# A change to a kernel

A Trainium2 kernel in raw Bass for eight cores. Each change is traced through the code before it is run; then its result is given, and at the end why.

## The inputs

From the reference program:

~~~python
D_MODEL = 2048
BATCH = 2
SEQ = 4096
DEPTH = 1
ROPE_THETA = 500000.0
EPS = 1e-6
A_GROUPS = 8
A_GROUP_DIM = 128
A_WIDTH = A_GROUPS * A_GROUP_DIM
CHUNK = 128
B_HEADS = 8
B_KV_HEADS = 2
B_HEAD_DIM = 128
B_WIDTH = B_HEADS * B_HEAD_DIM
IDX_HEADS = 16
IDX_DIM = 64
TOPK_MAX = 256
Q_BLOCK = 128
M_HEADS = 4
M_HEAD_DIM = 256
M_WIDTH = M_HEADS * M_HEAD_DIM
MEM_LEN = 256
SPLIT_SIZES = (
    A_WIDTH, A_WIDTH, A_WIDTH,
    B_WIDTH, B_KV_HEADS * B_HEAD_DIM, B_KV_HEADS * B_HEAD_DIM,
    B_WIDTH,
    IDX_HEADS * IDX_DIM, IDX_DIM, IDX_HEADS,
    M_WIDTH, M_WIDTH,
    D_MODEL, D_MODEL, D_MODEL,
)
D_IN = sum(SPLIT_SIZES)
SPLIT_OFFSETS = tuple(int(o) for o in np.cumsum(SPLIT_SIZES)[:-1])
def setup_inputs(seed: int = 0) -> dict:
    key = jax.random.key(seed)
    ks = jax.random.split(key, 24)
    f32 = jnp.float32
    nrm = lambda k, shape, scale: jax.random.normal(k, shape, f32) * scale
    L = DEPTH
    return {
        'x': jax.random.normal(ks[0], (BATCH, SEQ, D_MODEL), f32),
        'mem': jax.random.normal(ks[1], (BATCH, MEM_LEN, D_MODEL), f32),
        'positions': jnp.arange(SEQ, dtype=jnp.int32)[None, :]
                     + jax.random.randint(ks[2], (BATCH, 1), 0, 1024, dtype=jnp.int32),
        'norm_gain': 1.0 + nrm(ks[3], (L, D_MODEL), 0.01),
        'w_in': nrm(ks[4], (L, D_MODEL, D_IN), D_MODEL ** -0.5),
        'gmlp_ln_gain': 1.0 + nrm(ks[5], (L, A_WIDTH), 0.01),
        'gmlp_ln_bias': nrm(ks[6], (L, A_WIDTH), 0.01),
        'spatial_w': nrm(ks[7], (L, A_GROUPS, CHUNK, CHUNK), CHUNK ** -0.5),
        'spatial_b': 1.0 + nrm(ks[8], (L, A_GROUPS, CHUNK), 0.1),
        'w_branch_a': nrm(ks[9], (L, A_WIDTH, D_MODEL), A_WIDTH ** -0.5),
        'q_norm_gain': 1.0 + nrm(ks[10], (L, B_HEAD_DIM), 0.01),
        'k_norm_gain': 1.0 + nrm(ks[11], (L, B_HEAD_DIM), 0.01),
        'idx_k_ln_gain': 1.0 + nrm(ks[12], (L, IDX_DIM), 0.01),
        'idx_k_ln_bias': nrm(ks[13], (L, IDX_DIM), 0.01),
        'w_branch_b': nrm(ks[14], (L, B_WIDTH, D_MODEL), B_WIDTH ** -0.5),
        'mem_norm_gain': 1.0 + nrm(ks[15], (L, D_MODEL), 0.01),
        'w_mem_kv': nrm(ks[16], (L, D_MODEL, 2 * M_WIDTH), D_MODEL ** -0.5),
        'mem_q_norm_gain': 1.0 + nrm(ks[17], (L, M_HEAD_DIM), 0.01),
        'mem_k_norm_gain': 1.0 + nrm(ks[18], (L, M_HEAD_DIM), 0.01),
        'w_branch_m': nrm(ks[19], (L, M_WIDTH, D_MODEL), M_WIDTH ** -0.5),
        'w_out': nrm(ks[20], (L, D_MODEL, D_MODEL), D_MODEL ** -0.5),
    }
~~~

## The kernel

This version passes the check below. Parts that the changes do not touch are left out, as marked.

~~~python
import numpy as np
import concourse.bass as bass
import concourse.mybir as mybir
from concourse.bass_utils import run_bass_kernel_spmd
F32 = mybir.dt.float32
BF16 = mybir.dt.bfloat16
I32 = mybir.dt.int32
AF = mybir.ActivationFunctionType
ALU = mybir.AluOpType
AX = mybir.AxisListType
D = 2048
SEQ = 4096
NB = 8
NOWN = NB * 128
# ... lines 15 to 31 left out
class Signal:
    def __init__(self, nc, name, table, counted, step=1):
        self.sem = nc.alloc_semaphore(name)
        self.table = table
# ... lines 36 to 38 left out
    def mark(self, *event):
        self.n += self.step
        self.table[event] = self.n
        return self.sem
    def at(self, *event):
        return self.sem, self.table[event] if self.counted else self.table.get(event, 1)
class Banks:
# ... lines 46 to 50 left out
    def take(self, name, drained, bank=None):
        if bank is None:
            bank = self.i % self.n
            self.i += 1
        before, self.tenant[bank] = self.tenant[bank], drained
        self.where[name] = bank
        return bank, before
    def of(self, name):
        return self.where.get(name, 0)
class Mem:
# ... lines 61 to 63 left out
    def tile(self, name, free, dtype):
        free = list(free)
        size = int(np.prod(free)) * (2 if dtype == BF16 else 4)
        off = self.top
        self.top += (size + 31) // 32 * 32
        assert self.top <= SBUF_HI, f"{name}: {self.top} > {SBUF_HI}"
        t = self.nc.alloc_sbuf_tensor_at(name, [128, int(np.prod(free))], dtype, offset=off)
        ap = t[:, :]
        if len(free) == 2:
            ap = ap.rearrange("p (a b) -> p a b", a=free[0], b=free[1])
        elif len(free) == 3:
            ap = ap.rearrange("p (a b c) -> p a b c", a=free[0], b=free[1], c=free[2])
        return ap
class Prog:
    def __init__(self, nc, table, where, counted):
        self.nc = nc
        self.table = table
        self.counted = counted
        self.banks = Banks(where)
        self.PE = self.counter("pe_done")
        self.ACT = self.counter("act_done")
        self.DVE = self.counter("dve_done")
        self.POOL = self.counter("pool_done")
# ... lines 87 to 94 left out
        self.CM = self.counter("mask_in", 16)
# ... lines 96 to 100 left out
    def counter(self, name, step=1):
        return Signal(self.nc, name, self.table.setdefault(name, {}), self.counted, step)
    def declare(self):
        def di(name, shape, dt=F32):
            return self.nc.dram_tensor(name, list(shape), dt, kind="ExternalInput").ap()
# ... lines 106 to 125 left out
        self.y = self.nc.dram_tensor("y", [NOWN, D], F32, kind="ExternalOutput").ap()
    def plan(self):
        m = self.m = Mem(self.nc)
        self.psum = self.nc.alloc_psum_tensor("ps", [128, 8, 512], F32)
        self.ident = m.tile("ident", [128], BF16)
        self.ones = m.tile("ones", [128], BF16)
# ... lines 132 to 134 left out
        self.iwf = m.tile("iwf", [NB, 16], F32)
        self.cmnegb = m.tile("cmnegb", [512], BF16)
# ... lines 137 to 140 left out
        self.Vt = m.tile("Vt", [32, 256], BF16)
# ... lines 142 to 145 left out
        self.BT = m.tile("BT", [8, NOWN], BF16)
# ... lines 147 to 152 left out
        self.Sb = [m.tile("S0", [SEQ], F32)]
        b1e_top = m.top
        self.diag = [m.tile(f"diag{i}", [16, 128], BF16) for i in range(2)]
        self.negmT = m.tile("negmT", [32, 128], BF16)
        self.Sb.append(m.tile("S1", [SEQ], F32))
        m.top = b1e_top
        self.zb = [m.tile(f"zb{i}", [512], BF16) for i in range(4)]
        m.top = wbase
        self.relu = [m.tile(f"relu{i}", [512], BF16) for i in range(4)]
        self.Pb = [m.tile(f"P{i}", [512], BF16) for i in range(4)]
# ... lines 163 to 168 stand in the diff
        self.x = [m.tile(f"x{i}", [D], F32) for i in range(4)]
        assert m.top == s_top
        m.top = bt_top
        self.hTt = [m.tile(f"hTt{i}", [16, 128], BF16) for i in range(3)]
        self.kn = [m.tile(f"kn{i}", [4, 256], BF16) for i in range(2)]
        assert m.top == wbase
        m.top = s_top
        xs_top = m.top
        self.xs = [m.tile(f"xs{i}", [D], BF16) for i in range(3)]
        self.gain = m.tile("gain", [D], F32)
# ... lines 179 to 222 left out
        self.vln = m.tile("vln", [NB, 1024], BF16)
# ... lines 224 to 246 left out
    def bank(self, b):
        return self.psum[:, b, :]
    def bank_bf(self, b):
        return self.psum[:, b, :].bitcast(BF16)
# ... lines 251 to 255 left out
    def act_rows(self, e, site, bufs, t, dst, dst_free=None):
# ... lines 257 to 264 left out
        e.activation(out=sm[:, 1:2], in_=sm[:, 0:1], func=AF.Sqrt, bias=self.col(C_EPS), scale=1.0 / D).then_inc(self.ACT.mark(site, "sd", t), 1)
# ... lines 266 to 268 left out
        pb = self.bank_bf(self.banks.of((site, "tr", t, 0)))
        e.activation(out=dst[:, 0:8, :], in_=pb.rearrange("p (c t) -> p c t", c=8), func=AF.Copy).then_inc(self.ACT.mark(site, "hT", t), 1)
    def dve_rows(self, e, site, bufs, t, dst, dst_free=None):
        sm = bufs["small"][t % 4]
        e.wait_ge(*self.ACT.at(site, "sd", t))
        e.reciprocal(out=sm[:, 2:3], in_=sm[:, 1:2]).then_inc(self.DVE.mark(site, "rstd", t), 1)
# ... lines 275 to 278 left out
        e.scalar_tensor_tensor(out=bufs["xs"][t % 2], in0=bufs["x"][t % 2], scalar=sm[:, 2:3], in1=bufs["g"], op0=ALU.mult, op1=ALU.mult).then_inc(self.DVE.mark(site, "xs", t), 1)
# ... lines 280 to 282 left out
        pb = self.bank_bf(self.banks.of((site, "tr", t, 1)))
        e.tensor_copy(out=dst[:, 8:16, :], in_=pb.rearrange("p (c t) -> p c t", c=8)).then_inc(self.DVE.mark(site, "hT", t), 1)
    def pe_rows(self, e, site, bufs, t):
        e.wait_ge(*self.DVE.at(site, "xs", t))
        for half in range(2):
# ... lines 288 to 290 left out
            pb = self.bank_bf(b)
# ... lines 292 to 295 left out
    def pe_proj(self, e, name, drained, lhs, rhs, n=512, kc=16):
        b, before = self.banks.take(name, drained)
# ... lines 298 to 307 left out
    def pool_const(self, e):
        e.memset(self.identf, 0.0).then_inc(self.POOL.mark("const", 0), 1)
        e.wait_ge(*self.POOL.at("const", 0))
        e.affine_select(out=self.identf, in_=self.identf, pattern=[[-1, 128]], compare_op=ALU.not_equal, fill=1.0, base=0, channel_multiplier=1).then_inc(self.POOL.mark("const", 1), 1)
    def sp_const(self, e):
        e.dma_start(out=self.rows, in_=self.rows_d).then_inc(self.CONST.mark("rows"), 16)
        e.dma_start(out=self.cols, in_=self.cols_d).then_inc(self.CONST.mark("cols"), 16)
        e.dma_start(out=self.pow2, in_=self.pow2_d).then_inc(self.CONST.mark("all"), 16)
    def dve_const(self, e):
        e.memset(self.ones, 1.0).then_inc(self.DVE.mark("const", 0), 1)
        e.wait_ge(*self.POOL.at("const", 1))
        e.tensor_copy(out=self.ident, in_=self.identf).then_inc(self.DVE.mark("const", "all"), 1)
# ... lines 320 to 340 left out
    def pe_tr(self, e, t):
        e.wait_ge(*self.DVE.at("k", "xs", t))
        for half in range(2):
# ... lines 344 to 346 left out
            pb = self.bank_bf(b)
# ... lines 348 to 367 left out
    def pe_ktr(self, e, g):
        b, before = self.banks.take(("k", "ktr", g), (self.DVE, "k", "kT", g))
# ... lines 370 to 372 left out
        pb = self.bank_bf(b)
# ... lines 374 to 377 left out
        b, before = self.banks.take(("k", "itr", g), (self.ACT, "k", "ikT", g))
# ... lines 379 to 381 left out
        pb = self.bank_bf(b)
# ... lines 383 to 394 left out
    def act_hT(self, e, t):
# ... lines 396 to 399 left out
        pb = self.bank_bf(self.banks.of(("k", "tr", t, 0)))
# ... lines 401 to 420 left out
    def act_ikT(self, e, g):
        e.wait_ge(*self.PE.at("k", "itr", g))
        pb = self.bank_bf(self.banks.of(("k", "itr", g)))
# ... lines 424 to 471 left out
        e.reciprocal(out=sm[:, 2:3], in_=sm[:, 1:2]).then_inc(self.DVE.mark("k", "rstd", t), 1)
# ... lines 473 to 476 left out
    def dve_hT(self, e, t):
# ... lines 478 to 481 left out
        pb = self.bank_bf(self.banks.of(("k", "tr", t, 1)))
# ... lines 483 to 492 left out
    def dve_keys(self, e, t):
# ... lines 494 to 497 left out
        e.reciprocal(out=ks[:, 5:8], in_=ks[:, 5:8]).then_inc(self.DVE.mark("k", "krs", t), 1)
        e.wait_ge(*self.DVE.at("k", "krs", t))
        if tt == 0 and g >= 2:
            e.wait_ge(*self.PE.at("k", "ktr", g - 2))
            e.wait_ge(*self.POOL.at("k", "ikd", g - 2))
        for h in range(2):
            e.scalar_tensor_tensor(out=self.kn[g % 2][:, tt, h * 128:(h + 1) * 128], in0=ps[:, h * 128:(h + 1) * 128], scalar=ks[:, 6 + h:7 + h], in1=self.row(R_GK), op0=ALU.mult, op1=ALU.mult).then_inc(self.DVE.mark("k", "kn", t, h), 1)
        e.tensor_scalar(out=self.ikc[g % 2][:, tt, :], in0=ps[:, 256:320], scalar1=ks[:, 0:1], scalar2=ks[:, 5:6], op0=ALU.subtract, op1=ALU.mult).then_inc(self.DVE.mark("k", "ikn", t), 1)
    def dve_kT(self, e, g):
        e.wait_ge(*self.PE.at("k", "ktr", g))
        pb = self.bank_bf(self.banks.of(("k", "ktr", g)))
        e.tensor_copy(out=self.kT[:, :, g * 512:(g + 1) * 512], in_=pb.rearrange("p (h s) -> p h s", h=2)).then_inc(self.DVE.mark("k", "kT", g), 1)
# ... lines 510 to 525 left out
    def pool_rope(self, e, ev, x1, x2, cos, sin, tmp, before):
        a, b, c, d = tmp
        if before is not None:
            e.wait_ge(*self.POOL.at(*before))
        e.tensor_tensor(out=a, in0=x1, in1=cos, op=ALU.mult).then_inc(self.POOL.mark(*ev, "r", 0), 1)
        e.tensor_tensor(out=b, in0=x2, in1=sin, op=ALU.mult).then_inc(self.POOL.mark(*ev, "r", 1), 1)
        e.tensor_tensor(out=c, in0=x2, in1=cos, op=ALU.mult).then_inc(self.POOL.mark(*ev, "r", 2), 1)
        e.tensor_tensor(out=d, in0=x1, in1=sin, op=ALU.mult).then_inc(self.POOL.mark(*ev, "r", 3), 1)
        e.wait_ge(*self.POOL.at(*ev, "r", 3))
        e.tensor_tensor(out=x1, in0=a, in1=b, op=ALU.subtract).then_inc(self.POOL.mark(*ev, "r", 4), 1)
        e.tensor_tensor(out=x2, in0=c, in1=d, op=ALU.add).then_inc(self.POOL.mark(*ev), 1)
    def pool_kv(self, e):
        e.wait_ge(*self.ACT.at("k", "trig", 1))
        e.wait_ge(*self.CONST.at("all"))
        for g in range(8):
# ... lines 541 to 543 left out
            e.tensor_tensor(out=ikc, in0=ikc, in1=self.row(R_GIK).unsqueeze(1).to_broadcast([128, 4, 64]), op=ALU.mult).then_inc(self.POOL.mark("k", "ikg", g), 1)
            e.wait_ge(*self.POOL.at("k", "ikg", g))
            e.tensor_tensor(out=ikc, in0=ikc, in1=self.row(R_BIK).unsqueeze(1).to_broadcast([128, 4, 64]), op=ALU.add).then_inc(self.POOL.mark("k", "ikb", g), 1)
            kn = self.kn[g % 2].rearrange("p t (h d) -> p t h d", h=2)
            cosk = self.cos24[:, ts, 0:16].unsqueeze(2).to_broadcast([128, 4, 2, 16])
            sink = self.sin24[:, ts, 0:16].unsqueeze(2).to_broadcast([128, 4, 2, 16])
# ... lines 550 to 553 left out
            e.wait_ge(*self.POOL.at("k", "irope", g))
            if g >= 1:
                e.wait_ge(*self.PE.at("k", "itr", g - 1))
            e.tensor_copy(out=self.ikd.rearrange("p t (y d) -> p t y d", y=2), in_=ikc.unsqueeze(2).to_broadcast([128, 4, 2, 64])).then_inc(self.POOL.mark("k", "ikd", g), 1)
# ... lines 558 to 576 left out
    def pe_qtr(self, e, u):
        b, before = self.banks.take(("q", "tr", u), (self.DVE, "q", "T", u) if u < 16 else (self.ACT, "q", "T", u))
        if before:
            e.wait_ge(*before[0].at(*before[1:]))
        e.wait_ge(*self.POOL.at("q", "rope", u))
        pb = self.bank_bf(b)
        for c in range(4):
            i = e.transpose(out=pb[:, c * 128:(c + 1) * 128], in_=self.qn[u % 4][:, c * 128:(c + 1) * 128], identity=self.ident)
        i.then_inc(self.PE.mark("q", "tr", u), 1)
    def act_q(self, e):
        for u in range(34):
            if u < 32:
                ch, i, qs = self.q_where(u)
                ps = self.bank(self.banks.of(("q", "raw", u)))
                e.wait_ge(*self.PE.at("q", "raw", u))
                if u < 16:
                    if u >= 4:
                        e.wait_ge(*self.PE.at("q", "tr", u - 4))
                    e.activation(out=self.qn[u % 4], in_=ps, func=AF.Copy).then_inc(self.ACT.mark("q", "n", u), 1)
                else:
# ... lines 597 to 599 left out
                    for h in range(4):
# ... lines 601 to 604 left out
                        e.activation(out=self.qsq, in_=ps[:, h * 128:(h + 1) * 128], func=AF.Square, scale=float(128 ** -0.5), accum_out=ss[:, h:h + 1]).then_inc(self.ACT.mark("q", "sq", u, h), 1)
                    e.wait_ge(*self.ACT.at("q", "sq", u, 3))
                    e.activation(out=ss[:, 4:8], in_=ss[:, 0:4], func=AF.Sqrt, bias=self.col(C_EPS), scale=1.0).then_inc(self.ACT.mark("q", "sd", u), 1)
# ... lines 608 to 611 left out
    def act_qT(self, e, u):
        ch, i, qs = self.q_where(u)
        e.wait_ge(*self.PE.at("q", "tr", u))
        pb = self.bank_bf(self.banks.of(("q", "tr", u)))
        e.activation(out=self.qT[:, 4 * (ch - 2):4 * (ch - 1), qs], in_=pb[:, 0:512].rearrange("p (c t) -> p c t", c=4), func=AF.Copy).then_inc(self.ACT.mark("q", "T", u), 1)
    def dve_q(self, e):
        e.tensor_scalar(out=self.gqs, in0=self.row(R_GQ), scalar1=float(128 ** -0.5), scalar2=None, op0=ALU.mult).then_inc(self.DVE.mark("gqs"), 1)
        for u in range(2, 34):
            if u == 2:
                self.dve_kT(e, 7)
            if 16 <= u < 32:
                ps = self.bank(self.banks.of(("q", "raw", u)))
                ss = self.qss[u % 2]
                e.wait_ge(*self.ACT.at("q", "sd", u))
                e.reciprocal(out=ss[:, 8:12], in_=ss[:, 4:8]).then_inc(self.DVE.mark("q", "rs", u), 1)
                e.wait_ge(*self.DVE.at("q", "rs", u))
# ... lines 628 to 630 left out
                for h in range(4):
                    e.scalar_tensor_tensor(out=self.qn[u % 4][:, h * 128:(h + 1) * 128], in0=ps[:, h * 128:(h + 1) * 128], scalar=ss[:, 8 + h:9 + h], in1=self.gqs, op0=ALU.mult, op1=ALU.mult).then_inc(self.DVE.mark("q", "n", u, h), 1)
            if u < 18:
                ch, i, qs = self.q_where(u - 2)
                e.wait_ge(*self.PE.at("q", "tr", u - 2))
                pb = self.bank_bf(self.banks.of(("q", "tr", u - 2)))
                e.tensor_copy(out=self.iqT[:, 4 * ch:4 * ch + 4, qs], in_=pb[:, 0:512].rearrange("p (c t) -> p c t", c=4)).then_inc(self.DVE.mark("q", "T", u - 2), 1)
    def pool_q(self, e):
        e.dma_start(out=self.cmnegb, in_=self.cmneg_d).then_inc(self.CM.mark("all"), 16)
        for u in range(32):
# ... lines 641 to 645 left out
                nh, hd, f0 = 8, 8, 16
            else:
                e.wait_ge(*self.DVE.at("q", "n", u, 3))
                nh, hd, f0 = 4, 16, 0
            qn = self.qn[u % 4].rearrange("p (h d) -> p h d", h=nh)
            cos = self.cos24[:, 4 * i, f0:f0 + hd].unsqueeze(1).to_broadcast([128, nh, hd])
            sin = self.sin24[:, 4 * i, f0:f0 + hd].unsqueeze(1).to_broadcast([128, nh, hd])
            tmp = [r[:, u % 2 * 64:u % 2 * 64 + 64].rearrange("p (h d) -> p h d", h=nh) for r in self.rt]
            self.pool_rope(e, ("q", "rope", u), qn[:, :, 0:hd], qn[:, :, hd:2 * hd], cos, sin, tmp, ("q", "rope", u - 2) if u >= 2 else ("k", "ikd", 7))
    def idx_steps(self, i):
# ... lines 656 to 708 stand in the diff
        hi0, lo0, mid, cnt, tmp, thr = (self.bis[:, j:j + 1] for j in range(6))
        DVE = self.DVE
        e.wait_ge(*self.ACT.at("S", i, i))
        e.tensor_reduce(out=hi0, in_=Sv, axis=AX.X, op=ALU.max).then_inc(DVE.mark("hi", i), 1)
        ls = slice(i * 512, (i + 1) * 512)
        e.tensor_scalar(out=self.lmin, in0=S[:, ls], scalar1=-1.0e29, scalar2=2.0e30, op0=ALU.is_lt, op1=ALU.mult).then_inc(DVE.mark("lm", i), 1)
        e.wait_ge(*DVE.at("lm", i))
        e.tensor_tensor(out=self.lmin, in0=self.lmin, in1=S[:, ls], op=ALU.add).then_inc(DVE.mark("lm2", i), 1)
        e.wait_ge(*DVE.at("lm2", i))
        e.tensor_reduce(out=lo0, in_=self.lmin, axis=AX.X, op=ALU.min).then_inc(DVE.mark("lo", i), 1)
        e.wait_ge(*DVE.at("lo", i))
        if i > 0:
            e.tensor_reduce(out=tmp, in_=S[:, 0:i * 512], axis=AX.X, op=ALU.min).then_inc(DVE.mark("lo2", i), 1)
# ... lines 722 to 724 left out
        e.tensor_tensor(out=tmp, in0=lo0, in1=lo0, op=ALU.mult).then_inc(DVE.mark("b1", i), 1)
        e.wait_ge(*DVE.at("b1", i))
        e.scalar_tensor_tensor(out=tmp, in0=hi0, scalar=hi0, in1=tmp, op0=ALU.mult, op1=ALU.add).then_inc(DVE.mark("b2", i), 1)
        e.wait_ge(*DVE.at("b2", i))
        e.tensor_scalar(out=tmp, in0=tmp, scalar1=1.0, scalar2=-1.0e-4, op0=ALU.add, op1=ALU.mult).then_inc(DVE.mark("b3", i), 1)
# ... lines 730 to 736 left out
        e.tensor_scalar(out=self.wtab, in0=self.pow2, scalar1=tmp, scalar2=None, op0=ALU.mult).then_inc(DVE.mark("b7", i), 1)
        e.wait_ge(*DVE.at("b7", i))
        e.tensor_tensor(out=mid, in0=lo0, in1=self.wtab[:, 0:1], op=ALU.add).then_inc(DVE.mark("mid", i, -1), 1)
        for k in range(NIT):
# ... lines 741 to 743 left out
            e.tensor_scalar(out=tmp, in0=cnt, scalar1=TOPK - 0.5, scalar2=self.wtab[:, k:k + 1], op0=ALU.is_ge, op1=ALU.mult).then_inc(DVE.mark("up", i, k), 1)
# ... lines 745 to 747 left out
        e.tensor_tensor(out=thr, in0=mid, in1=self.wtab[:, NIT:NIT + 1], op=ALU.subtract).then_inc(DVE.mark("thr", i), 1)
        e.wait_ge(*DVE.at("thr", i))
        nt = 4 * (i + 1)
        for c8 in range((nt + 7) // 8):
            n8 = min(8, nt - c8 * 8)
            if c8 > 0:
                e.wait_ge(*self.PE.at("mT", i, c8 - 1))
            e.tensor_scalar(out=self.negc[:, 0:n8 * 128], in0=S[:, c8 * 1024:c8 * 1024 + n8 * 128], scalar1=thr, scalar2=-30000.0, op0=ALU.is_lt, op1=ALU.mult).then_inc(DVE.mark("negc", i, c8), 1)
            e.wait_ge(*self.PE.at("mT", i, c8))
            if i >= 1 and c8 == 0:
# ... lines 758 to 837 stand in the diff
        return (n // 2 % 4 + n % 2) % 2 == 0
    def gate_sig(self, n):
        return self.DVE if self.gate_on_vector(n) else self.POOL
    def pe_gate(self, e, site, j0):
        for n in range(16):
            ch, c, hs = self.gate_where(n)
            j = j0 + ch
            if n % 8 == 0:
                e.wait_ge(*self.W[j % 2].at("w", j))
            wc = (c % 4) * 128
            self.pe_proj(e, (site, "z", n), (self.ACT, site, "z", n), lambda k: self.wbuf[j % 2][:, k, wc:wc + 128], lambda k: self.hT[:, k, hs])
    def act_gate(self, e, site, zb):
        for n in range(16):
# ... lines 851 to 853 left out
            e.activation(out=zb[n % 4], in_=self.bank(self.banks.of((site, "z", n))), func=AF.Silu).then_inc(self.ACT.mark(site, "z", n), 1)
    def dve_gate(self, e, site, zb, XT):
        for n in range(16):
            if self.gate_on_vector(n):
                ch, c, hs = self.gate_where(n)
                e.wait_ge(*self.ACT.at(site, "z", n))
                e.tensor_tensor(out=XT[:, c, hs], in0=XT[:, c, hs], in1=zb[n % 4], op=ALU.mult).then_inc(self.DVE.mark(site, "gated", n), 1)
    def pool_gate_unit(self, e, site, zb, XT, n):
        if not self.gate_on_vector(n):
            ch, c, hs = self.gate_where(n)
            e.wait_ge(*self.ACT.at(site, "z", n))
            e.tensor_tensor(out=XT[:, c, hs], in0=XT[:, c, hs], in1=zb[n % 4], op=ALU.mult).then_inc(self.POOL.mark(site, "gated", n), 1)
    def pool_gate_b(self, e):
        for j in (5, 6):
            self.pool_w(e, j, self.w_in, O_BZ + (j - 5) * 512, 512, None)
        for n in range(16):
            self.pool_gate_unit(e, "B", self.zb, self.BT, n)
# ... lines 871 to 882 left out
    def pe_mnorm(self, e, site, u, n):
        b, before = self.banks.take((site, "ss", u), (self.ACT, site, "ln", u))
        if before:
            e.wait_ge(*before[0].at(*before[1:]))
        for dc in range(2):
            e.wait_ge(*self.ACT.at(site, "sq", u, dc))
            i = e.matmul(self.bank(b)[:, 0:n], lhsT=self.ones, rhs=self.msq[2 * (u % 2) + dc][:, 0:n], start=(dc == 0), stop=(dc == 1))
        i.then_inc(self.PE.mark(site, "ss", u), 1)
    def act_mnorm(self, e, site, u, n):
        for dc in range(2):
# ... lines 893 to 895 left out
            elif site == "mq":
                e.wait_ge(*self.PE.at("km", "ss", u + 2))
            e.activation(out=self.msq[2 * (u % 2) + dc][:, 0:n], in_=self.bank(self.banks.of((site, "raw", u, dc)))[:, 0:n], func=AF.Square).then_inc(self.ACT.mark(site, "sq", u, dc), 1)
# ... lines 899 to 902 left out
        elif site == "mq":
            e.wait_ge(*self.DVE.at("km", "n", u + 2, 1))
        e.activation(out=sd, in_=self.bank(self.banks.of((site, "ss", u)))[:, 0:n], func=AF.Ln, bias=self.col(C_EPS), scale=1.0 / 256).then_inc(self.ACT.mark(site, "ln", u), 1)
        e.wait_ge(*self.ACT.at(site, "ln", u))
        e.activation(out=sd, in_=sd, func=AF.Exp, scale=-0.5).then_inc(self.ACT.mark(site, "rstd", u), 1)
    def dve_mnorm(self, e, site, u, n, dst, gain):
        e.wait_ge(*self.ACT.at(site, "rstd", u))
        for dc in range(2):
            e.scalar_tensor_tensor(out=dst(dc), in0=self.bank(self.banks.of((site, "raw", u, dc)))[:, 0:n], scalar=gain[:, dc:dc + 1], in1=self.msd[u % 2][:, 0:n], op0=ALU.mult, op1=ALU.mult).then_inc(self.DVE.mark(site, "n", u, dc), 1)
    def pe_mem(self, e):
# ... lines 913 to 941 left out
        for u in range(8):
            h, hs = u // 2, slice((u % 2) * 512, (u % 2 + 1) * 512)
            for mt in range(2):
                b, before = self.banks.take(("ml", u, mt), (self.ACT, "mP", u, mt))
# ... lines 946 to 950 left out
            b, before = self.banks.take(("ms", u), (self.DVE, "mrs", u))
# ... lines 952 to 965 left out
    def act_mem(self, e):
# ... lines 967 to 971 left out
        for ch in range(2):
            for mt in range(2):
                e.wait_ge(*self.PE.at("vm", ch, mt))
                e.activation(out=self.vm[:, mt, ch * 512:(ch + 1) * 512], in_=self.bank(self.banks.of(("vm", ch, mt))), func=AF.Copy).then_inc(self.ACT.mark("vm", ch, mt), 1)
        for u in range(8):
            self.act_mnorm(e, "mq", u, 512)
        for u in range(8):
            for mt in range(2):
# ... lines 980 to 982 left out
                e.activation(out=self.mP[mt], in_=self.bank(self.banks.of(("ml", u, mt))), func=AF.Exp).then_inc(self.ACT.mark("mP", u, mt), 1)
        self.act_gate(e, "M", self.zm)
    def dve_mem(self, e):
        e.tensor_scalar(out=self.gms[:, 0:2], in0=self.col(C_GMQ0, 2), scalar1=float(256 ** -0.5), scalar2=None, op0=ALU.mult).then_inc(self.DVE.mark("gms"), 1)
# ... lines 987 to 994 left out
        for u in range(8):
            h, hs = u // 2, slice((u % 2) * 512, (u % 2 + 1) * 512)
            rs = self.mrs[u % 2]
# ... lines 998 to 1069 left out
    def dve_gmlp(self, e):
        e.wait_ge(*self.POOL.at("tril"))
        e.tensor_copy(out=self.wsT, in_=self.wsf).then_inc(self.DVE.mark("wsT"), 1)
        for i in range(NB):
# ... lines 1074 to 1080 left out
            e.reciprocal(out=sm[:, 15:16], in_=sm[:, 14:15]).then_inc(self.DVE.mark("vrs", i), 1)
            e.wait_ge(*self.DVE.at("vrs", i))
            if i >= 3:
                e.wait_ge(*self.POOL.at("vln", i - 3))
            e.tensor_scalar(out=self.vt[i % 3], in0=self.gv, scalar1=sm[:, 12:13], scalar2=sm[:, 15:16], op0=ALU.subtract, op1=ALU.mult).then_inc(self.DVE.mark("vn", i), 1)
        e.wait_ge(*self.LN.at("all"))
        e.wait_ge(*self.ACT.at("A", "u", 15))
        e.wait_ge(*self.POOL.at("vln", NB - 1))
        for i in range(NB):
            qs = slice(i * 128, (i + 1) * 128)
            for gh in range(2):
                t1 = self.vt[(i * 2 + gh) % 3][:, 0:512]
                e.wait_ge(*self.PE.at("sg", i, gh))
                e.tensor_tensor(out=t1, in0=self.bank(self.banks.of(("sg", i, gh))), in1=self.sbt[:, gh * 4:(gh + 1) * 4, :].rearrange("p g t -> p (g t)"), op=ALU.add).then_inc(self.DVE.mark("sgb", i, gh), 1)
                e.wait_ge(*self.DVE.at("sgb", i, gh))
                e.tensor_tensor(out=self.AT[:, gh * 4:(gh + 1) * 4, qs], in0=t1.rearrange("p (g t) -> p g t", g=4), in1=self.AT[:, gh * 4:(gh + 1) * 4, qs], op=ALU.mult).then_inc(self.DVE.mark("sgu", i, gh), 1)
        e.wait_ge(*self.DVE.at("sgu", NB - 1, 1))
# ... lines 1098 to 1101 left out
    def pool_merge(self, e):
        branches = ((O_GA, self.w_a), (O_GB, self.w_b), (O_GM, self.w_m))
        for n in range(96):
# ... lines 1105 to 1112 left out
            if bi > 0:
                e.wait_ge(*self.DVE.at("gy", n))
                dst = self.accm[:, nn, hs] if bi == 1 else self.mergedT[:, nq * 4 + nn, hs]
                if bi == 2:
                    e.wait_ge(*self.POOL.at("merged", n - 8))
                e.tensor_tensor(out=dst, in0=self.accm[:, nn, hs], in1=self.sg[n % 3], op=ALU.add).then_inc(self.POOL.mark("merged", n), 1)
    def pe_merge(self, e):
        for n in range(96):
            qb, nq, bi, nn, hs = self.merge_where(n)
            j = 21 + qb
            XT = (self.AT, self.BT, self.MT)[bi]
# ... lines 1124 to 1129 left out
    def merge_free(self, n):
        return self.DVE.at("gy", n) if self.merge_where(n)[2] == 0 else self.POOL.at("merged", n)
    def act_merge(self, e):
        for n in range(96):
# ... lines 1134 to 1136 left out
            e.activation(out=self.sg[n % 3], in_=self.bank(self.banks.of(("g", n))), func=AF.Sigmoid).then_inc(self.ACT.mark("sg", n), 1)
    def dve_merge(self, e):
        for n in range(96):
# ... lines 1140 to 1143 left out
            if bi == 0:
                dst = self.accm[:, nn, hs]
                if nq >= 1:
                    e.wait_ge(*self.POOL.at("merged", n - 8))
            e.tensor_tensor(out=dst, in0=self.bank(self.banks.of(("y", n))), in1=self.sg[n % 3], op=ALU.mult).then_inc(self.DVE.mark("gy", n), 1)
    def out_where(self, n):
        dch, i = n // NB, n % NB
# ... lines 1151 to 1167 left out
    def dve_out(self, e):
        for n in range(32):
# ... lines 1170 to 1173 left out
            e.tensor_tensor(out=self.ot[n % 3], in0=self.bank(self.banks.of(("out", n))), in1=self.xo[n % 3], op=ALU.add).then_inc(self.DVE.mark("res", n), 1)
# ... lines 1175 to 1194 left out
    def scalar_program(self, e):
# ... lines 1196 to 1198 left out
        self.act_dsa(e)
# ... lines 1200 to 1209 left out
    def vector_program(self, e):
# ... lines 1211 to 1214 left out
        self.dve_dsa(e)
        self.stage_end(e, 2)
        self.dve_gate(e, "B", self.zb, self.BT)
        self.stage_end(e, 3)
        self.dve_mem(e)
        self.stage_end(e, 4)
        self.dve_gmlp(e)
        self.stage_end(e, 5)
        self.dve_merge(e)
        self.stage_end(e, 6)
        self.dve_out(e)
    def gpsimd_program(self, e):
        self.pool_const(e)
        self.pool_wkv(e)
# ... lines 1229 to 1234 stand in the diff
        self.pool_mem(e)
        self.stage_end(e, 4)
        self.pool_gmlp(e)
        self.stage_end(e, 5)
        self.pool_merge(e)
        self.stage_end(e, 6)
        self.pool_out(e)
    def sync_program(self, e):
        self.sp_kv(e)
        self.stage_end(e, 1)
# ... lines 1245 to 1254 left out
def build_program():
    table, where = {}, {}
    for counted in (False, True):
        nc = bass.Bass("TRN2", target_bir_lowering=False)
        prog = Prog(nc, table, where, counted)
# ... lines 1260 to 1273 left out
def _get_prog():
    if not _PROG:
        _PROG.append(build_program())
    return _PROG[0]
def make_in_maps(x, mem, positions, norm_gain, w_in, gmlp_ln_gain, gmlp_ln_bias, spatial_w, spatial_b, w_branch_a,
# ... lines 1279 to 1303 left out
    for c in range(8):
        b, j = c // 4, c % 4
        own = np.concatenate([np.arange((j + 4 * i) * 128, (j + 4 * i + 1) * 128) for i in range(NB)])
        tiles = [[4 * i + j] + [4 * i + q for q in range(4) if q != j] for i in range(NB)]
        order = np.concatenate([np.arange(t * 128, (t + 1) * 128) for grp in tiles for t in grp])
        cm = np.zeros((128, 4, 128), np.float32)
        for n, q in enumerate(tiles[0]):
            if q > j:
                cm[:, n, :] = NEG
            elif q == j:
                cm[:, n, :] = np.where(tt[None, :] <= tt[:, None], 0.0, NEG)
        m = dict(shared)
        m["xall"] = np.ascontiguousarray(x[b][order])
        m["xown"] = np.ascontiguousarray(x[b][own])
        m["pos"] = np.ascontiguousarray(positions[b][order].reshape(32, 128).T)
        m["memx"] = mem[b]
        m["cmneg"] = cm.reshape(128, 512)
        in_maps.append(m)
    return in_maps
def kernel(**inputs):
# ... lines 1324 to 1327 left out
    for c in range(8):
        b, j = c // 4, c % 4
        yc = np.asarray(res.results[c]["y"])
        for i in range(NB):
# ... lines 1332 to 1334 left out
~~~

## The check

Each version is built for the chip and then run in the instruction-level simulator with its race detector on. The run must end, and the outputs must be finite and agree with the reference within bounds. A version can fail by a data race, a semaphore race, a deadlock, NaN or inf, wrong values, a read of memory that it has not written, or a refusal by the build. The simulator fills memory that was never written with NaN and refuses most reads of bytes that still belong to an earlier tile. The race detector takes semaphore waits and drains, with what follows from them, as order. Queue order serves between TensorE's matmuls and transposes, except in the row-tile case below; on another engine it does not order a compute instruction's write after an earlier compute instruction's read, whatever the distance. It also counts as data races, when nothing orders them, two engines on one PSUM bank and 32-partition quadrant, reads included; two matmuls from different row tiles of one tiling mode into one bank and quadrant; and two Pool instructions in which different Q7 cores both read or both write the same 16 partitions, the cores being counted from each operand's start partition. A wait on an engine's compute instruction covers its earlier compute instructions. Most reads of SBUF or PSUM bytes last written under another tensor's name are refused, padding included.

## Change 1, to the kernel above

~~~diff
--- before.py
+++ after.py
@@ -163,6 +163,7 @@
         self.negc = m.tile("negc", [1024], BF16)
         self.lmin = m.tile("lmin", [512], F32)
         self.rsum = [m.tile(f"rsum{i}", [512], F32) for i in range(2)]
+        self.osb = [m.tile(f"osb{i}", [512], F32) for i in range(2)]
         self.junkb = m.tile("junkb", [SEQ], BF16)
         assert m.top <= b1_top
         m.top = b1_top
@@ -656,53 +657,86 @@
         return [(c, h) for c in range(i + 1) for h in range(16)]
     def att_steps(self, i):
         return [(kvh, kt) for kvh in range(2) for kt in range(4 * (i + 1))]
-    def relu_no(self, i, n):
-        return 16 * (i * (i + 1) // 2) + n
+    def idx_back(self, i, n, back):
+        n -= back
+        while n < 0 and i > 0:
+            i -= 1
+            n += 16 * (i + 1)
+        return (i, n) if n >= 0 else None
+    def att_back(self, i, n, back):
+        n -= back
+        while n < 0 and i > 0:
+            i -= 1
+            n += 8 * (i + 1)
+        return (i, n) if n >= 0 else None
+    def idx_ticks(self, i):
+        ticks = [("prod0", i, 0)]
+        for n, (c, h) in enumerate(self.idx_steps(i)):
+            ticks.append(("idx", i, n))
+            if h == 1 and c > 0:
+                ticks.append(("S", i, c - 1))
+        return ticks + [("S", i, i)]
+    def att_ticks(self, i):
+        nt = 4 * (i + 1)
+        ticks = [("mask", i, c8) for c8 in range((nt + 7) // 8)] + [("logit0", i, 0)]
+        for n in range(2 * nt):
+            ticks.append(("att", i, n))
+            if n == nt:
+                ticks.append(("fin", i, 0))
+        return ticks + [("fin", i, 1)]
+    def dsa_order(self):
+        order = self.idx_ticks(0) + self.idx_ticks(1)
+        for i in range(NB):
+            a = self.att_ticks(i)
+            b = self.idx_ticks(i + 2) if i + 2 < NB else []
+            na = nb = 0
+            while na < len(a) or nb < len(b):
+                if nb == len(b) or (na < len(a) and na * len(b) <= nb * len(a)):
+                    order.append(a[na])
+                    na += 1
+                else:
+                    order.append(b[nb])
+                    nb += 1
+        return order
     def pe_prod(self, e, i, n):
         c, h = self.idx_steps(i)[n]
         p, sub = h // 2, h % 2
         half = slice(sub * 64, (sub + 1) * 64)
-        b, before = self.banks.take(("prod", i, n), (self.ACT, "relu", i, n), (0, 1, 5)[n % 3])
+        b, before = self.banks.take(("prod", i, n), (self.ACT, "relu", i, n), n % 2)
         if before:
             e.wait_ge(*before[0].at(*before[1:]))
         e.matmul(self.bank(b), lhsT=self.iqT[half, p, i * 128:(i + 1) * 128], rhs=self.ikT[half, c * 512:(c + 1) * 512], start=True, stop=True).then_inc(self.PE.mark("prod", i, n), 1)
-    def pe_idx(self, e, i):
+    def pe_idx(self, e, i, n):
         steps = self.idx_steps(i)
-        dg = self.diag[i % 2]
-        e.wait_ge(*self.DVE.at("diag", i))
-        self.pe_prod(e, i, 0)
-        self.pe_prod(e, i, 1)
-        for n, (c, h) in enumerate(steps):
-            last = c == i
-            if h == 0:
-                b, before = self.banks.take(("score", i, c), (self.ACT, "S", i, c), 2 + c % 2)
-                if before:
-                    e.wait_ge(*before[0].at(*before[1:]))
-            e.wait_ge(*self.ACT.at("relu", i, n))
-            m = e.matmul(self.bank(b), lhsT=dg[:, h, :], rhs=self.relu[n % 4], start=(h == 0), stop=(h == 15 and not last))
-            m.then_inc(self.PE.mark("wsum", i, n), 1)
-            if h == 15 and last:
-                e.wait_ge(*self.CM.at("all"))
-                e.matmul(self.bank(b), lhsT=self.ident, rhs=self.cmnegb, start=False, stop=True).then_inc(self.PE.mark("score", i, c), 1)
-            elif h == 15:
-                self.PE.table[("score", i, c)] = self.PE.n
-            if n + 2 < len(steps):
-                self.pe_prod(e, i, n + 2)
-    def act_idx(self, e, i):
-        for n, (c, h) in enumerate(self.idx_steps(i)):
-            e.wait_ge(*self.PE.at("prod", i, n))
-            if n >= 4:
-                e.wait_ge(*self.PE.at("wsum", i, n - 4))
-            e.activation(out=self.relu[n % 4], in_=self.bank(self.banks.of(("prod", i, n))), func=AF.Relu).then_inc(self.ACT.mark("relu", i, n), 1)
-            if h == 15:
-                if i >= 2:
-                    e.wait_ge(*self.DVE.at("negc", i - 2, (4 * (i - 1) + 7) // 8 - 1))
-                e.wait_ge(*self.PE.at("score", i, c))
-                e.activation(out=self.Sb[i % 2][:, c * 512:(c + 1) * 512], in_=self.bank(self.banks.of(("score", i, c))), func=AF.Copy).then_inc(self.ACT.mark("S", i, c), 1)
-    def dve_diag(self, e, i):
+        c, h = steps[n]
+        last = c == i
+        if h == 0:
+            b, before = self.banks.take(("score", i, c), (self.ACT, "S", i, c), (2, 7)[c % 2])
+            if before:
+                e.wait_ge(*before[0].at(*before[1:]))
+        b = self.bank(self.banks.of(("score", i, c)))
+        e.wait_ge(*self.ACT.at("relu", i, n))
+        e.matmul(b, lhsT=self.diag[i % 2][:, h, :], rhs=self.relu[n % 4], start=(h == 0), stop=(h == 15 and not last)).then_inc(self.PE.mark("wsum", i, n), 1)
+        if h == 15 and last:
+            e.wait_ge(*self.CM.at("all"))
+            e.matmul(b, lhsT=self.ident, rhs=self.cmnegb, start=False, stop=True).then_inc(self.PE.mark("masked", i), 1)
+        if n + 2 < len(steps):
+            self.pe_prod(e, i, n + 2)
+    def act_relu(self, e, i, n):
+        e.wait_ge(*self.PE.at("prod", i, n))
+        back = self.idx_back(i, n, 4)
+        if back:
+            e.wait_ge(*self.PE.at("wsum", *back))
+        e.activation(out=self.relu[n % 4], in_=self.bank(self.banks.of(("prod", i, n))), func=AF.Relu).then_inc(self.ACT.mark("relu", i, n), 1)
+    def act_score(self, e, i, c):
         if i >= 2:
-            e.wait_ge(*self.PE.at("score", i - 2, i - 2))
-        e.tensor_tensor(out=self.diag[i % 2], in0=self.ident.unsqueeze(1).to_broadcast([128, 16, 128]), in1=self.iwf[:, i, :].unsqueeze(2).to_broadcast([128, 16, 128]), op=ALU.mult).then_inc(self.DVE.mark("diag", i), 1)
+            e.wait_ge(*self.DVE.at("negc", i - 2, (4 * (i - 1) + 7) // 8 - 1))
+        e.wait_ge(*(self.PE.at("masked", i) if c == i else self.PE.at("wsum", i, 16 * c + 15)))
+        e.activation(out=self.Sb[i % 2][:, c * 512:(c + 1) * 512], in_=self.bank(self.banks.of(("score", i, c))), func=AF.Copy).then_inc(self.ACT.mark("S", i, c), 1)
+    def pool_diag(self, e, i):
+        if i >= 2:
+            e.wait_ge(*self.PE.at("masked", i - 2))
+        e.tensor_tensor(out=self.diag[i % 2], in0=self.ident.unsqueeze(1).to_broadcast([128, 16, 128]), in1=self.iwf[:, i, :].unsqueeze(2).to_broadcast([128, 16, 128]), op=ALU.mult).then_inc(self.POOL.mark("diag", i), 1)
     def dve_bis(self, e, i):
         S, nk = self.Sb[i % 2], 512 * (i + 1)
         Sv = S[:, 0:nk]
@@ -758,80 +792,89 @@
                 e.wait_ge(*self.PE.at("sum", i - 1, 8 * i - 1))
             pb = self.bank_bf(self.banks.of(("mT", i, c8)))
             e.tensor_copy(out=self.negmT[:, c8 * 8:c8 * 8 + n8, :], in_=pb[:, 0:n8 * 128].rearrange("p (c t) -> p c t", c=n8)).then_inc(DVE.mark("negmT", i, c8), 1)
-    def pe_mask(self, e, i):
-        nt = 4 * (i + 1)
-        for c8 in range((nt + 7) // 8):
-            n8 = min(8, nt - c8 * 8)
-            b, before = self.banks.take(("mT", i, c8), (self.DVE, "negmT", i, c8), 4 + c8 % 2)
-            if before:
-                e.wait_ge(*before[0].at(*before[1:]))
-            e.wait_ge(*self.DVE.at("negc", i, c8))
-            pb = self.bank_bf(b)
-            for t8 in range(n8):
-                m = e.transpose(out=pb[:, t8 * 128:(t8 + 1) * 128], in_=self.negc[:, t8 * 128:(t8 + 1) * 128], identity=self.ident)
-            m.then_inc(self.PE.mark("mT", i, c8), 1)
+    def pe_mask(self, e, i, c8):
+        n8 = min(8, 4 * (i + 1) - c8 * 8)
+        b, before = self.banks.take(("mT", i, c8), (self.DVE, "negmT", i, c8), 3 + c8 % 2)
+        if before:
+            e.wait_ge(*before[0].at(*before[1:]))
+        e.wait_ge(*self.DVE.at("negc", i, c8))
+        pb = self.bank_bf(b)
+        for t8 in range(n8):
+            m = e.transpose(out=pb[:, t8 * 128:(t8 + 1) * 128], in_=self.negc[:, t8 * 128:(t8 + 1) * 128], identity=self.ident)
+        m.then_inc(self.PE.mark("mT", i, c8), 1)
     def pe_logit(self, e, i, n):
         kvh, kt = self.att_steps(i)[n]
-        b, before = self.banks.take(("logit", i, n), (self.ACT, "P", i, n), 4 + n % 2)
+        b, before = self.banks.take(("logit", i, n), (self.ACT, "P", i, n), 3 + n % 2)
         if before:
             e.wait_ge(*before[0].at(*before[1:]))
         lg4 = self.bank(b).rearrange("p (h t) -> p h t", h=4)
         e.matmul(lg4, lhsT=self.kT[:, kvh, kt * 128:(kt + 1) * 128], rhs=self.qT[:, 4 * kvh:4 * kvh + 4, i * 128:(i + 1) * 128], start=True, stop=False)
         e.wait_ge(*self.DVE.at("negmT", i, kt // 8))
         e.matmul(lg4, lhsT=self.ident, rhs=self.negmT[:, kt, :].unsqueeze(1).to_broadcast([128, 4, 128]), start=False, stop=True).then_inc(self.PE.mark("logit", i, n), 1)
-    def pe_att(self, e, i):
+    def pe_att(self, e, i, n):
         nt = 4 * (i + 1)
-        steps = self.att_steps(i)
-        self.pe_logit(e, i, 0)
-        for n, (kvh, kt) in enumerate(steps):
-            if kt == 0:
-                bo, before = self.banks.take(("o", i, kvh), (self.DVE, "BT", i, kvh), 6 if kvh == 0 else 2)
+        kvh, kt = self.att_steps(i)[n]
+        if n + 1 < 2 * nt:
+            self.pe_logit(e, i, n + 1)
+        if kt == 0:
+            for name, bank in (("o", 5), ("os", 6)):
+                b, before = self.banks.take((name, i, kvh), (self.ACT, name, i, kvh), bank)
                 if before:
                     e.wait_ge(*before[0].at(*before[1:]))
-                bs, before = self.banks.take(("os", i, kvh), (self.DVE, "rsum", i, kvh), 7 if kvh == 0 else 3)
-                if before:
-                    e.wait_ge(*before[0].at(*before[1:]))
-            if n + 1 < len(steps):
-                self.pe_logit(e, i, n + 1)
-            e.wait_ge(*self.ACT.at("P", i, n))
-            e.matmul(self.bank(bo), lhsT=self.Vt[:, kt, kvh * 128:(kvh + 1) * 128], rhs=self.Pb[n % 4], start=(kt == 0), stop=(kt == nt - 1))
-            e.matmul(self.bank(bs), lhsT=self.ones, rhs=self.Pb[n % 4], start=(kt == 0), stop=(kt == nt - 1)).then_inc(self.PE.mark("sum", i, n), 1)
-    def act_att(self, e, i):
-        for n in range(len(self.att_steps(i))):
-            e.wait_ge(*self.PE.at("logit", i, n))
-            if n >= 4:
-                e.wait_ge(*self.PE.at("sum", i, n - 4))
-            elif i >= 1:
-                e.wait_ge(*self.PE.at("sum", i - 1, 8 * i - 1))
-            e.activation(out=self.Pb[n % 4], in_=self.bank(self.banks.of(("logit", i, n))), func=AF.Exp).then_inc(self.ACT.mark("P", i, n), 1)
-    def dve_att(self, e, i):
-        nt = 4 * (i + 1)
-        for kvh in range(2):
-            e.wait_ge(*self.PE.at("sum", i, (kvh + 1) * nt - 1))
-            rs = self.rsum[kvh]
-            e.reciprocal(out=rs, in_=self.bank(self.banks.of(("os", i, kvh)))).then_inc(self.DVE.mark("rsum", i, kvh), 1)
-            e.wait_ge(*self.DVE.at("rsum", i, kvh))
-            e.tensor_tensor(out=self.BT[:, 4 * kvh:4 * kvh + 4, i * 128:(i + 1) * 128], in0=self.bank(self.banks.of(("o", i, kvh))).rearrange("p (h t) -> p h t", h=4), in1=rs.rearrange("p (h t) -> p h t", h=4), op=ALU.mult).then_inc(self.DVE.mark("BT", i, kvh), 1)
+        e.wait_ge(*self.ACT.at("P", i, n))
+        e.matmul(self.bank(5), lhsT=self.Vt[:, kt, kvh * 128:(kvh + 1) * 128], rhs=self.Pb[n % 4], start=(kt == 0), stop=(kt == nt - 1))
+        e.matmul(self.bank(6), lhsT=self.ones, rhs=self.Pb[n % 4], start=(kt == 0), stop=(kt == nt - 1)).then_inc(self.PE.mark("sum", i, n), 1)
+    def act_p(self, e, i, n):
+        e.wait_ge(*self.PE.at("logit", i, n))
+        back = self.att_back(i, n, 4)
+        if back:
+            e.wait_ge(*self.PE.at("sum", *back))
+        e.activation(out=self.Pb[n % 4], in_=self.bank(self.banks.of(("logit", i, n))), func=AF.Exp).then_inc(self.ACT.mark("P", i, n), 1)
+    def act_fin(self, e, i, kvh):
+        e.wait_ge(*self.PE.at("sum", i, 4 * (i + 1) * (kvh + 1) - 1))
+        if i >= 1:
+            e.wait_ge(*self.POOL.at("BT", i - 1, kvh))
+        e.activation(out=self.osb[kvh], in_=self.bank(5), func=AF.Copy).then_inc(self.ACT.mark("o", i, kvh), 1)
+        e.activation(out=self.rsum[kvh], in_=self.bank(6), func=AF.Ln).then_inc(self.ACT.mark("os", i, kvh), 1)
+        e.wait_ge(*self.ACT.at("os", i, kvh))
+        e.activation(out=self.rsum[kvh], in_=self.rsum[kvh], func=AF.Exp, scale=-1.0).then_inc(self.ACT.mark("rs", i, kvh), 1)
+    def pool_fin(self, e, i, kvh):
+        e.wait_ge(*self.ACT.at("rs", i, kvh))
+        four = lambda ap: ap.rearrange("p (h t) -> p h t", h=4)
+        e.tensor_tensor(out=self.BT[:, 4 * kvh:4 * kvh + 4, i * 128:(i + 1) * 128], in0=four(self.osb[kvh]), in1=four(self.rsum[kvh]), op=ALU.mult).then_inc(self.POOL.mark("BT", i, kvh), 1)
     def pe_dsa(self, e):
-        self.pe_idx(e, 0)
+        for kind, i, n in self.dsa_order():
+            if kind == "prod0":
+                e.wait_ge(*self.POOL.at("diag", i))
+                self.pe_prod(e, i, 0)
+                self.pe_prod(e, i, 1)
+            elif kind == "idx":
+                self.pe_idx(e, i, n)
+            elif kind == "mask":
+                self.pe_mask(e, i, n)
+            elif kind == "logit0":
+                self.pe_logit(e, i, 0)
+            elif kind == "att":
+                self.pe_att(e, i, n)
+    def act_dsa(self, e):
+        for kind, i, n in self.dsa_order():
+            if kind == "idx":
+                self.act_relu(e, i, n)
+            elif kind == "S":
+                self.act_score(e, i, n)
+            elif kind == "att":
+                self.act_p(e, i, n)
+            elif kind == "fin":
+                self.act_fin(e, i, n)
+    def dve_dsa(self, e):
         for i in range(NB):
-            if i + 1 < NB:
-                self.pe_idx(e, i + 1)
-            self.pe_mask(e, i)
-            self.pe_att(e, i)
-    def act_dsa(self, e):
-        self.act_idx(e, 0)
-        for i in range(NB):
-            if i + 1 < NB:
-                self.act_idx(e, i + 1)
-            self.act_att(e, i)
-    def dve_dsa(self, e):
-        self.dve_diag(e, 0)
-        for i in range(NB):
-            if i + 1 < NB:
-                self.dve_diag(e, i + 1)
             self.dve_bis(e, i)
-            self.dve_att(e, i)
+    def pool_dsa(self, e):
+        for kind, i, n in self.dsa_order():
+            if kind == "prod0":
+                self.pool_diag(e, i)
+            elif kind == "fin":
+                self.pool_fin(e, i, n)
     def gate_where(self, n):
         return n // 8, n // 2, slice((n % 2) * 512, (n % 2 + 1) * 512)
     def gate_on_vector(self, n):
@@ -1229,6 +1272,7 @@
         self.pool_kv(e)
         self.pool_q(e)
         self.stage_end(e, 1)
+        self.pool_dsa(e)
         self.stage_end(e, 2)
         self.pool_gate_b(e)
         self.stage_end(e, 3)
~~~

### Trace

1. Diff, in order.
 - Hunk 1: two `osb` tiles, [512] F32, 2 × 2048 bytes, placed between `rsum` and `junkb` under `assert m.top <= b1_top`.
 - Hunk 2: `relu_no` goes. `idx_back`, `att_back`, `idx_ticks`, `att_ticks` and `dsa_order` arrive, giving one merged tick list for PE, ACT and Pool. `prod` moves to banks 0/1 and `score` to 2/7. A "masked" event replaces "score". `diag` moves from DVE to Pool.
 - Hunk 3: mask and logit move to banks 3/4, "o" to 5, "os" to 6. The drain of "o"/"os" moves from DVE to ACT (`act_fin`, into `osb` and `rsum`). Pool writes `BT`. `dve_dsa` keeps only `dve_bis`.
 - Hunk 4: `self.pool_dsa(e)` goes between Pool's stage ends 1 and 2.

2. Space. Counted from `wbase`: relu 4096, Pb 4096, negc 2048, lmin 2048, rsum 4096, osb 4096, junkb 8192, which makes 28672 bytes. `b1_top` is set in a line left out, so no total against it can be formed.

3. Relu ring. `idx_back(i, n, 4)` for n = 1, i = 2 gives i = 1, n = -3 + 32 = 29, and `idx_steps(1)` has 32 entries. 29 % 4 = 1 = n % 4, so the slot is the right one. `act_relu` waits for `wsum` of that step, the last reader of the slot. `att_back` works the same way with 8(i+1) steps: (1, 0) goes back to (0, 4). Both rings close.

4. Prod and score banks. `pe_idx(n)` waits `ACT.at("relu", i, n)` and then issues `prod(n+2)` into bank n % 2, whose tenant is exactly relu n. Each block has an even step count, so the parity holds across blocks. Score c = 2 reuses bank 2 and waits S(i, 0), whose tick follows idx n = 17, well before n = 32. Within the index work alone the order is consistent.

5. Diag on Pool. Both inputs and the output are SBUF tensors and no PSUM is touched, so the operands are legal for that engine. The rewrite of `diag[i % 2]` waits `PE.at("masked", i - 2)`, which comes after every wsum of block i-2. The writer of `iwf` is not printed. The read sits after `stage_end(e, 1)`, whose body is left out too.

6. Mask and logit banks. For i = 0: `mT(0,0)` takes bank 3, `logit(0,0)` takes bank 3 after `negmT(0,0)`, and `logit(0,1)` takes bank 4. DVE's negc c8 needs `mT(i, c8-1)`, and the mask ticks stand at the head of `att_ticks`. Could S(i+2, 0), which waits on the last negc of block i, sit ahead of a mask? At i = 5 there are three masks in 54 a-ticks against 137 b-ticks. a[2] is emitted at nb = 6, while S(7,0) comes after idx 17. It does not.

7. Drain of "o"/"os". `act_fin` waits the last `sum` of the half and, for i ≥ 1, `POOL.at("BT", i - 1, kvh)`, the last reader of `osb[kvh]` and `rsum[kvh]`. Ln and Exp on `rsum` have `ACT.at("os", i, kvh)` between them. Pool waits "rs", which also covers the earlier copy into `osb`. As data flow this is sound.

8. The remaining question is order: where does PE wait for that drain, and where does ACT perform it? In `pe_att`, when `kt == 0`, `take((name, i, kvh), (self.ACT, name, i, kvh), bank)` returns the former tenant. For i = 0, kvh = 1 (n = nt = 4) that tenant of bank 5 is `(ACT, "o", 0, 0)`, so PE waits for it inside tick att(0,4). In `att_ticks`, `if n == nt: ticks.append(("fin", i, 0))` places fin(0,0) after att(0,4). With those two ticks adjacent this would work: ACT does P(0,4), whose logit was issued in att(0,3), then fin, and PE goes on. It therefore depends on what `dsa_order` puts between them.

9. The merge by hand for i = 0. a has 1 mask, 1 logit0, 8 att and 2 fin, so len 12; att(0,4) is a[6] and fin(0,0) is a[7]. b = `idx_ticks(2)` has 1 prod0, 48 idx, S(2,0), S(2,1) and S(2,2), so len 52. The rule emits a[na] once `na * 52 <= nb * 12`. a[6] needs 312 ≤ 12 nb, so nb = 26. a[7] needs 364 ≤ 12 nb, so nb = 31. Ticks b[26] to b[30] fall between them. b[1+n] is idx n up to 17, b[19] is S(2,0), and from there idx n is b[n+2]. The five ticks are thus idx(2,24) to idx(2,28).

10. PE on arriving at att(0,4): idx(2,23) was its last index tick and issued `prod(2,25)`. PE issues logit(0,5) and then stops at the wait for `ACT "o" (0,0)`. `prod(2,26)` is issued only in `pe_idx(2,24)`, which is later in PE's program.

11. ACT over the same ticks: act_p(0,4), relu(2,24) and relu(2,25) can all run, since products 24 and 25 exist and their wsum waits (20, 21) are met. Next is relu(2,26) with `e.wait_ge(*self.PE.at("prod", i, n))` for n = 26. That product has not been issued. `act_fin(0,0)` lies beyond relu(2,28).

12. Can either side get past? The two-deep prefetch covers two index ticks and five are needed. A wait holds an engine's later instructions, and ACT is strict FIFO by the Trainium skill's page on PSUM. TensorE's reordering only pulls weight loads ahead, while matmuls stay in program order, so `prod(2,26)` cannot pass the blocked matmul. DVE and Pool hold nothing that would increment either semaphore. PE waits on ACT's "o" and ACT waits on PE's "prod": a cycle on every schedule.

13. Other i, briefly. At i = 1 the lengths are 21 and 69 + … = 1 + 64 + 4 = 69, so about 3.8 b-ticks come per a-tick (69 over 1 + 1 + 16 + 2 = 20, correcting the 21). The same shape recurs, but the first block already stops.

14. Before that point the new work is idx 0, idx 1, mask 0 and four attention steps. The checks of steps 3 to 7 show no unordered pair in it. What is unseen includes `b1_top`, `stage_end` and the writer of `iwf`. The certain fault is the circular wait at att(0,4), so the version is expected to hang, found by the simulator stopping.

Verdict before the run: it deadlocks (chance of passing: 3 in 100).

### Result

The version deadlocked.

~~~text
DeadlockException: Deadlock detected!
simulate(): machine quiescent with 5 timeline(s) still parked — deadlock:
  Core 0: PE waits for ACT, ACT waits for PE.
  Core 0: PE is stuck at I-3167 (EventSemaphore, just before kernel.py:825): act_done (Sem101) is 437 and must be >= 441. ACT I-13805 (Activation, kernel.py:730) would add 1, but comes 2 instructions after I-13803, where ACT is stuck; 1122 more instructions would add to it.
  Core 0: ACT is stuck at I-13803 (EventSemaphore, just before kernel.py:730): pe_done (Sem100) is 367 and must be >= 370. PE I-3171 (Matmult, kernel.py:826) would add 1, but comes 4 instructions after I-3167, where PE is stuck; 2000 more instructions would add to it.
  Core 0: SP is stuck at I-20869 (EventSemaphore, just before kernel.py:256): stage_done (Sem104) is 6 and must be >= 10. PL I-20481 (Drain, just before kernel.py:308) would add 1, but comes 42 instructions after I-20439, where PL is stuck; 23 more instructions would add to it.
  Core 0: DVE is stuck at I-18210 (EventSemaphore, just before kernel.py:794): pe_done (Sem100) is 367 and must be >= 421. PE I-3171 (Matmult, kernel.py:826) would add 1, but comes 4 instructions after I-3167, where PE is stuck; 2000 more instructions would add to it.
  Core 0: PL is stuck at I-20439 (EventSemaphore, just before kernel.py:844): act_done (Sem101) is 437 and must be >= 443. ACT I-13805 (Activation, kernel.py:730) would add 1, but comes 2 instructions after I-13803, where ACT is stuck; 1122 more instructions would add to it.
~~~

## Trying a fix

Steps 8 to 12 found it. act_done 441 is "o" (0,0), past relu 26 to 28 of block 2; pe_done 370 is its prod 26, past sum (0,4) and wsum 24. The drain's tick must precede the attention tick that waits for it, whatever the merge inserts.

~~~diff
--- before.py
+++ after.py
@@ -681,7 +681,7 @@
         ticks = [("mask", i, c8) for c8 in range((nt + 7) // 8)] + [("logit0", i, 0)]
         for n in range(2 * nt):
-            ticks.append(("att", i, n))
             if n == nt:
                 ticks.append(("fin", i, 0))
+            ticks.append(("att", i, n))
         return ticks + [("fin", i, 1)]
     def dsa_order(self):
~~~

The `fin` tick now needs only sum (i, nt - 1), issued in the attention tick before it, and PE finds banks 5 and 6 released by an earlier tick. Every printed cross-engine wait then points to an earlier tick, or to work of its own tick that needs only earlier ones. Space is unchanged. The risk left is a race or wrong value later in the stage, which the early stop hid; the printed waits show none. Chance of passing: 88 in 100.

The patched version passed the check.

The pass confirms that the cycle is gone, in the simulator alone and not on a chip. The patch cures it: no wait is added, and only fin(i, 0) and att(i, nt) trade places in the merged list. It gives up running P(i, nt) on ACT ahead of the half's drain. fin(i, 1) already stood ahead of the next block's attention. "needs only sum (i, nt - 1)" is false for i ≥ 1: `act_fin` also waits `POOL.at("BT", i - 1, kvh)`.

## Why change 1 failed

Nothing that an engine runs ahead of a PSUM drain may need work that PE issues only after its wait for that drain. Here ACT had relu(2,26) ahead of fin(0,0), and PE issued prod(2,26) only after its wait in att(0,4). Before the change, half 1 of "o" and "os" used banks 2 and 3, which it shared with the scores and not with half 0. The rule comes from the code's program order and the message; the Trainium skill's page on PSUM adds strict FIFO on ScalarE and program-order matmuls, so a chip would hang too (not run).

The trace in hindsight. Steps 8 to 12 decided it, and their tick positions hold.

Step 13 is false twice. "about 3.8 b-ticks come per a-tick": 69 over 20 is 3.45. "The same shape recurs" at i = 1: att(1,8) is emitted at nb = 35 and fin(1,0) at nb = 38, so only idx(3,33), S(3,1) and idx(3,34) lie between. PE's idx(3,32) has already issued prod(3,34), so ACT reaches fin there. The shape does recur at i = 2: idx(4,42) to idx(4,44) lie between, and prod(4,44) is not yet issued. Step 14's list of the work before the stop is also short: the merge puts diag 2, idx(2,0) to idx(2,23) and S(2,0) ahead of att(0,4) as well.

The pass of the patched version settles, for the simulator, the unprinted `iwf` writer of step 5; the unseen `b1_top` of step 2 is bounded by an assert of the build, which change 1 had already passed.

To carry over. When several engines run one merged tick list, check whether the tick draining a PSUM bank comes after the tick whose matmul waits for that drain. If it does, it can still work, but only if nothing that the draining engine runs first needs what the matmul's engine issues after its wait: count the ticks of other work between them against the prefetch depth.
